# A change to a kernel

A Trainium2 kernel in Tile for eight cores. Each change is traced through the code before it is run; then its result is given, and at the end why.

## The inputs

From the reference program:

~~~python
D_MODEL = 2048
BATCH = 1
SEQ = 256
DEPTH = 1
GRID_W = 64
CTX_LEN = 256
N_MIXERS = 4
ALPHA = (2.0 * DEPTH) ** 0.25
BETA = (8.0 * DEPTH) ** -0.25
Q_BLOCK = 128
ROPE_THETA = 10000.0
LN_EPS = 1e-6
RMS_EPS = 1e-6
N_MOD = 6
HEAD_DIM = 128
GQA_HEADS = D_MODEL // HEAD_DIM
GQA_KV_HEADS = GQA_HEADS // 4
GQA_GROUP = GQA_HEADS // GQA_KV_HEADS
GQA_QKV = (GQA_HEADS + 2 * GQA_KV_HEADS) * HEAD_DIM
DIFF_HEADS = D_MODEL // (2 * HEAD_DIM)
POOL_WINDOWS = (2, 4, 8, 16)
POOL_GROUP = D_MODEL // len(POOL_WINDOWS)
N_GROUPS = 4
EXPERTS_PER_GROUP = 4
N_EXPERTS = N_GROUPS * EXPERTS_PER_GROUP
TOP_K = 2
EXPERT_FF = 3 * D_MODEL // 8
kernel_name = "hybrid_interleaved_diffusion_trunk"
_drawn_inputs = setup_float32
def setup_float32(seed: int = 0) -> dict:
    key = jax.random.key(0)
    ks = iter(jax.random.split(key, 32))
    d, L = D_MODEL, DEPTH
    nA, nB, nC, nD = _n_uses(0), _n_uses(1), _n_uses(2), _n_uses(3)
    def nrm(shape, std):
        return jax.random.normal(next(ks), shape, jnp.float32) * std
    return {
        'x': nrm((BATCH, SEQ, d), 1.0),
        'c': nrm((BATCH, d), 1.0),
        'ctx': nrm((BATCH, CTX_LEN, d), 1.0),
        'c_ctx': nrm((d,), 1.0),
        'mod_w': nrm((L, d, N_MOD * d), 0.5 * d ** -0.5),
        'mod_b': nrm((L, N_MOD * d), 0.02),
        'ln_g': 1.0 + nrm((L, 2, d), 0.05),
        'ln_b': nrm((L, 2, d), 0.02),
        'rt_grp_w': nrm((L, d, N_GROUPS), d ** -0.5),
        'rt_grp_b': nrm((L, N_GROUPS), 0.01),
        'rt_exp_w': nrm((L, d, N_EXPERTS), d ** -0.5),
        'rt_exp_b': nrm((L, N_EXPERTS), 0.01),
        'ex_w_gate': nrm((L, N_EXPERTS, d, EXPERT_FF), d ** -0.5),
        'ex_w_up': nrm((L, N_EXPERTS, d, EXPERT_FF), d ** -0.5),
        'ex_w_down': nrm((L, N_EXPERTS, EXPERT_FF, d), BETA * EXPERT_FF ** -0.5),
        'conv_in_w': nrm((nA, d, 3 * d), d ** -0.5),
        'conv_w': nrm((nA, 3, d), 3 ** -0.5),
        'conv_out_w': nrm((nA, d, d), BETA * d ** -0.5),
        'pool_w': nrm((nB, len(POOL_WINDOWS), POOL_GROUP, POOL_GROUP), BETA * POOL_GROUP ** -0.5),
        'pool_scale': 1.0 + nrm((nB, d), 0.1),
        'gqa_qkv_w': nrm((nC, d, GQA_QKV), d ** -0.5),
        'gqa_qk_norm': 1.0 + nrm((nC, 2, HEAD_DIM), 0.05),
        'gqa_out_w': nrm((nC, GQA_HEADS * HEAD_DIM, d), BETA * d ** -0.5),
        'diff_qkv_w': nrm((nD, d, 3 * d), d ** -0.5),
        'diff_lambda': nrm((nD, 4, HEAD_DIM), 0.1),
        'diff_subln': 1.0 + nrm((nD, 2 * HEAD_DIM), 0.05),
        'diff_out_w': nrm((nD, d, d), BETA * d ** -0.5),
    }
def setup_float32(seed=0):
    import zlib
    import numpy as np
    out = dict(_drawn_inputs(seed))
    spreads = {}
    factors = {'mod_b': 3.306, 'rt_grp_b': 64.0, 'rt_exp_b': 46.954}
    for name, (base, spread) in spreads.items():
        noise = np.random.default_rng([zlib.crc32(name.encode()), seed]).standard_normal(out[name].shape)
        drawn = base * np.exp(spread * noise) if base else spread * noise
        out[name] = __import__('jax').numpy.asarray(drawn.astype(out[name].dtype))
    for name, factor in factors.items():
        out[name] = (out[name] * factor).astype(out[name].dtype)
    return out
def setup_inputs():
    return {k: jnp.asarray(v).astype(jnp.bfloat16) for k, v in setup_float32(0).items()}
~~~

## The kernel

This version passes the check below. Parts that the changes do not touch are left out, as marked.

~~~python
from concourse import bass, mybir
ALPHA = 2.0 ** 0.25
EPS = 1e-6
ACT = mybir.ActivationFunctionType
ALU = mybir.AluOpType
AX = mybir.AxisListType
BF = mybir.dt.bfloat16
F32 = mybir.dt.float32
U32 = mybir.dt.uint32
CORES = ("core_a", "core_b", "hbm")
G = [list(range(8))]
KB = 1024
E = mybir.EngineType
ENG = (E.PE, E.DVE, E.Activation, E.Pool, E.SP)
def input_shard_spec():
    return {
        "c": (None, CORES),
        "mod_w": (None, CORES, None),
        "conv_w": (None, None, CORES),
        "conv_out_w": (None, CORES, None),
        "ex_w_gate": (None, CORES, None, None),
        "ex_w_up": (None, CORES, None, None),
        "ex_w_down": (None, CORES, None, None),
    }
def kernel(tc, ins, outs):
    nc = tc.nc
    out = outs[0]
    with (
        tc.sbuf_pool(name="big", bufs=1) as big,
        tc.sbuf_pool(name="sb", bufs=1) as sb,
        tc.psum_pool(name="ps", bufs=1) as psp,
        tc.manual_schedule(engines=set(ENG)),
    ):
        last = []
        def follow(d, before):
            tc.add_manual_dep(
                d.ins,
                before.ins.name,
                mybir.DependencyInfo(mybir.DependencyClass.Sync, mybir.DependencyReason.DATA),
                reason="pace",
            )
        def load(dst, src, after=()):
            n = dst.shape[1] // 2
            for h in (slice(0, n), slice(n, 2 * n)):
                d = nc.sync.dma_start(out=dst[:, h], in_=src[:, h])
                if len(last) >= 3:
                    follow(d, last[-3])
                for i in after:
                    follow(d, i)
                after = ()
                last.append(d)
        def at(name, shape, dt, kb):
            return big.tile(shape, dt, name=name, offset=int(kb * KB))
        allp_a = sb.tile([128, 8, 32], F32, name="allp_a")
        allp_b = sb.tile([128, 8, 32], F32, name="allp_b")
        allp_d = sb.tile([128, 8, 16], F32, name="allp_d")
        allp_c = sb.tile([128, 8, 16], F32, name="allp_c")
        recvb = sb.tile([128, 8, 16, 32], BF, name="recvb")
        h2a = sb.tile([128, 2, 2048], BF, name="h2a")
        comba = sb.tile([128, 2, 16], F32, name="comba")
        hgy = sb.tile([128, 8, 512], BF, name="hgy")
        send = sb.tile([128, 8, 16, 32], BF, name="send")
        x_sb = at("x_sb", [128, 2, 2048], BF, 0)
        m01 = [at(f"m01_{a}", [128, 4096], BF, 8 + 8 * a) for a in range(2)]
        win = [at(f"win{i}", [128, 16, 256], BF, 24 + 8 * i) for i in range(3)]
        wout = at("wout", [128, 2, 2048], BF, 136)
        rtg = at("rtg", [16, 128, 4], BF, 72)
        rte = at("rte", [16, 128, 16], BF, 73)
        gc = [at(f"gc{h}", [128, 256], F32, 80 + h) for h in range(2)]
        u = [at(f"u{h}", [128, 258], F32, 82 + 1.5 * h) for h in range(2)]
        y = at("y", [128, 2, 256], BF, 85)
        mrest = {i: at(f"m{i}", [128, 2, 2048], BF, kb) for i, kb in ((2, 144), (3, 152), (4, 72), (5, 80))}
        xT = at("xT", [128, 4096], BF, 48)
        hT = at("hT", [128, 4096], BF, 56)
        z1 = at("z1", [128, 16, 32], F32, 64)
        xn1 = at("xn1", [128, 16, 32], F32, 66)
        tmp1 = at("tmp1", [128, 16, 32], F32, 68)
        zz1 = at("zz1", [128, 16, 64], BF, 70)
        xTv = xT[:].rearrange("p (d t) -> p d t", d=16)
        hTv = hT[:].rearrange("p (d t) -> p d t", d=16)
        wg, wu, wd = {}, {}, {}
        for e, base in ((0, 88), (1, 0)):
            for f in range(3):
                wg[e, f] = at(f"wg{e}{f}", [128, 16, 256], BF, base + 16 * f)
                wu[e, f] = at(f"wu{e}{f}", [128, 16, 256], BF, base + 16 * f + 8)
            for q in range(4):
                wd[e, q] = at(f"wd{e}{q}", [128, 6, 512], BF, base + 48 + 6 * q)
        diag_g = at("diag_g", [128, 16, 128], BF, 72)
        Rr = at("Rr", [128, 2048], BF, 76)
        yg0 = at("yg0", [128, 2048], BF, 80)
        yg1 = [at(f"yg1_{i}", [128, 512], BF, 84 + i) for i in range(2)]
        acts = [at(f"act{f}", [128, 128], BF, 86 + 0.25 * f) for f in range(6)]
        rows1 = sb.tile([128, 128], BF, name="rows1")
        rows2 = sb.tile([128, 128], BF, name="rows2")
        nc.vector.memset(rows1[:], 0.0)
        nc.gpsimd.memset(rows2[:], 0.0)
        nc.scalar.dma_start(out=rows1[96:98, :], in_=ins["c"][0, :].rearrange("(a p) -> a p", p=128))
        nc.scalar.dma_start(out=rows1[0:96, :], in_=ins["mod_b"][0, :].rearrange("(a p) -> a p", p=128))
# ... lines 99 to 103 left out
        rtb = sb.tile([1, 20], BF, name="rtb")
# ... lines 105 to 109 left out
        pid_sp = nc.sync.partition_id()
        def load_win(i):
            load(
                win[i][:],
                ins["conv_in_w"][0, :, bass.ds(pid_sp * 256 + i * 2048, 256)].rearrange("(a p) f -> p a f", p=128),
            )
        def load_mod(i):
            load(mrest[i][:], ins["mod_w"][0, :, i * 2048 : (i + 1) * 2048].rearrange("(a p) f -> p a f", p=128))
        def load_g(e, f, after=()):
            load(wg[e, f][:], ins["ex_w_gate"][0, e, :, f * 256 : (f + 1) * 256].rearrange("(a p) f -> p a f", p=128), after)
        def load_u(e, f, after=()):
            load(wu[e, f][:], ins["ex_w_up"][0, e, :, f * 256 : (f + 1) * 256].rearrange("(a p) f -> p a f", p=128), after)
        def load_gu(e, f, after=()):
            load_g(e, f, after)
            load_u(e, f)
        def load_d(e, q):
            load(wd[e, q][:], ins["ex_w_down"][0, e, :, q * 512 : (q + 1) * 512].rearrange("(a p) f -> p a f", p=128))
        load_win(1)
# ... lines 128 to 132 left out
        ident = sb.tile([128, 128], BF, name="ident")
        upper = sb.tile([128, 128], BF, name="upper")
        ones = sb.tile([128, 128], BF, name="ones")
# ... lines 136 to 142 left out
        dmask = sb.tile([128, 32], F32, name="dmask")
        nc.vector.tensor_reduce(out=dmask[:], in_=ident[:].rearrange("p (q t) -> p t q", q=4), axis=AX.X, op=ALU.add)
        mean_w = sb.tile([128, 128], BF, name="mean_w")
        nc.vector.memset(mean_w[:], 1.0 / 2048)
        iota = sb.tile([128, 128], F32, name="iota")
        nc.gpsimd.iota(iota[:], pattern=[[1, 128]], base=0, channel_multiplier=0, allow_small_or_imprecise_dtypes=True)
        epst = sb.tile([128, 1], F32, name="epst")
        nc.gpsimd.memset(epst[:], EPS / ALPHA**2)
        junk = sb.tile([128, 4], F32, name="junk")
        pid_v = nc.vector.partition_id()
        pt = psp.tile([128, 128], BF, name="pt", tag="p0")
        nc.tensor.transpose(pt[:], rows1[:], ident[:])
        cols1 = sb.tile([128, 128], F32, name="cols1")
        nc.vector.tensor_copy(cols1[:], pt[:])
        s_act = sb.tile([128, 2], BF, name="s_act")
        nc.scalar.activation(s_act[:], cols1[:, 96:98], ACT.Silu)
        pt2 = psp.tile([128, 128], BF, name="pt2", tag="p1")
        nc.tensor.transpose(pt2[:], rows2[:], ident[:])
        cols2 = sb.tile([128, 128], F32, name="cols2")
# ... lines 162 to 167 left out
        ) as cc:
            sems = list(cc.sems)
            def gemv(ps, col, lhs):
                for a in range(2):
                    nc.tensor.matmul(ps[:, col : col + 1], lhsT=lhs(a), rhs=s_act[:, a : a + 1], start=(a == 0), stop=(a == 1))
            def scatter(src, dst, d0, d1):
                recv = sems.pop()
                inc = cc.remote_dma_broadcast_einops(
                    dst[:, :, d0:d1, :].rearrange("p r d t -> p r (d t)"),
                    src[:, :, d0:d1, :].rearrange("p r d t -> p r (d t)"),
                    remote_sem=recv,
                    rearrange="R p S f -> S p R f",
                )
                return recv, inc
            def send_mod(ps, n, name, allp):
                part = sb.tile([128, n], F32, name=f"part_{name}")
                nc.vector.tensor_copy(part[:], ps)
                recv = sems.pop()
                inc = cc.remote_dma_broadcast_einops(allp[:], part[:], remote_sem=recv, repeat="R p f -> S p R f")
                return recv, inc
            def recv_mod(h, n, name, bias, allp):
                res = sb.tile([128, n], F32, name=f"mod_{name}")
                cc.wait_inc(*h, acquire=[allp[:]])
                nc.vector.tensor_reduce(out=res[:], in_=allp[:].rearrange("p r f -> p f r"), axis=AX.X, op=ALU.add)
                nc.vector.tensor_tensor(out=res[:], in0=res[:], in1=bias, op=ALU.add)
                return res
            pm = psp.tile([128, 32], F32, name="pm", tag="p2")
# ... lines 195 to 197 left out
            rtw = sb.tile([128, 20, 16], BF, name="rtw")
            prt = psp.tile([128, 20, 16], BF, name="prt", tag="p6")
# ... lines 200 to 205 left out
            for k in range(8):
                px = psp.tile([128, 2, 256], BF, name=f"px{k}", tag=f"p{3 + k % 4}")
# ... lines 208 to 217 left out
            sc1 = sb.tile([128, 16], F32, name="sc1")
# ... lines 219 to 228 left out
            AB = xT[:, 0:1040].rearrange("p (d m) -> p d m", d=16)
# ... lines 230 to 232 left out
            for n, i in enumerate((1, 2, 0)):
                for h in range(2):
                    pc = psp.tile([128, 256], F32, name=f"pc{i}{h}", tag=f"p{2 * n + h}")
# ... lines 236 to 239 left out
                    if n == 1 and h == 0:
                        pm2 = psp.tile([128, 16], F32, name="pm2", tag="p7")
# ... lines 242 to 249 left out
                    elif i == 2:
                        nc.vector.tensor_tensor(out=u[h][:, 1:257], in0=pc[:], in1=gc[h][:], op=ALU.mult)
                        cw = [cols1[:, 98 + 2 * k + h : 99 + 2 * k + h] for k in range(3)]
                        nc.vector.tensor_scalar(gc[h][:], u[h][:, 0:256], cw[0], None, ALU.mult)
                        for k in (1, 2):
# ... lines 255 to 259 left out
            for k in range(8):
                po = psp.tile([128, 2, 256], F32, name=f"po{k}", tag=f"p{k % 7}")
# ... lines 262 to 269 left out
                for j in range(2):
# ... lines 271 to 273 left out
                    else:
                        nc.scalar.activation(dst[:, j], src[:, j], ACT.Copy, scale=m2[:, d : d + 1])
                    if k % 4 == 3 and j:
                        gate = ev
                if k == 3:
                    h_o = [scatter(send, recvb, 0, 8)]
                    pm34 = psp.tile([128, 32], F32, name="pm34", tag="p7")
                    for i in (3, 4):
                        for j in range(16):
                            gemv(pm34, (i - 3) * 16 + j, lambda a: mrest[i][:, a, j * 128 : (j + 1) * 128])
                    hb = send_mod(pm34[:], 32, "b", allp_b)
            h_o.append(scatter(send, recvb, 8, 16))
            load_u(0, 0, (gate,))
            load_gu(0, 1)
            load_mod(5)
            mod34 = recv_mod(hb, 32, "b", cols1[:, 48:80], allp_b)
            m3, m4 = mod34[:, 0:16], mod34[:, 16:32]
            A2 = sb.tile([128, 16], F32, name="A2")
            B2 = sb.tile([128, 16], F32, name="B2")
            nc.vector.scalar_tensor_tensor(out=A2[:], in0=m4, scalar=1.0, in1=g1, op0=ALU.add, op1=ALU.mult)
            nc.vector.scalar_tensor_tensor(out=B2[:], in0=m4, scalar=1.0, in1=b1, op0=ALU.add, op1=ALU.mult)
            nc.vector.tensor_tensor(out=B2[:], in0=B2[:], in1=m3, op=ALU.add)
            diag_a = xT[:, 2048:4096].rearrange("p (d m) -> p d m", d=16)
            R1 = hT[0:65, 2048:4096]
            nc.vector.tensor_copy(AB[:, :, 0], A2[:])
            nc.vector.tensor_copy(AB[:, :, 64], B2[:])
            for q in range(4):
                pR = psp.tile([65, 512], F32, name=f"pR{q}", tag=("p2", "p3", "p4", "p6")[q])
                for j in range(4):
                    nc.tensor.matmul(pR[:, j * 128 : (j + 1) * 128], lhsT=AB[:, 4 * q + j, :], rhs=ident[:], start=True, stop=True)
                if q % 2:
                    nc.vector.tensor_copy(R1[:, q * 512 : (q + 1) * 512], pR[:])
                else:
                    nc.scalar.copy(R1[:, q * 512 : (q + 1) * 512], pR[:])
            lgx = sb.tile([32, 16], F32, name="lgx")
            nc.gpsimd.memset(lgx[:], -3.0e38)
            for d in range(16):
                if d % 2:
                    nc.scalar.activation(diag_a[:, d, :], ident[:], ACT.Copy, scale=A2[:, d : d + 1])
                else:
                    nc.vector.tensor_scalar(diag_a[:, d, :], ident[:], A2[:, d : d + 1], None, ALU.mult)
            wAB = at("wAB", [128, 16, 41], F32, 66)
            ones_f = sb.tile([128, 32], F32, name="ones_f")
            nc.gpsimd.memset(ones_f[:], 1.0)
            nc.gpsimd.memset(wAB[:], 1.0 / 2048)
            rtwv = rtw[:].rearrange("p e d -> p d e")
            nc.gpsimd.tensor_tensor(out=wAB[:, :, 0:20], in0=rtwv, in1=A2[:].unsqueeze(2).broadcast_to([128, 16, 20]), op=ALU.mult)
            nc.gpsimd.tensor_tensor(out=wAB[:, :, 21:41], in0=rtwv, in1=B2[:].unsqueeze(2).broadcast_to([128, 16, 20]), op=ALU.mult)
            nc.scalar.activation(junk[:, 0:1], epst[:], ACT.Sqrt)
            def bc_t(v):
                return v.unsqueeze(2).broadcast_to([128, 16, 32])
            def bc_d(v):
                return v.unsqueeze(1).broadcast_to([128, 16, 32])
            pst = psp.tile([128, 64], F32, name="pst", tag="p1")
            pyt = [psp.tile([128, 256], F32, name=f"pyt{h}", tag=f"p{2 + h}") for h in range(2)]
            plg = psp.tile([32, 21], F32, name="plg", tag="p6")
            pz = [psp.tile([128, 256], F32, name=f"pz1{h}", tag=("p0", "p5")[h]) for h in range(2)]
            for h in range(2):
                sl = slice(8 * h, 8 * h + 8)
                cc.wait_inc(*h_o[h], acquire=[recvb[:, :, sl, :]])
                nc.tensor.matmul(pz[h][:], lhsT=ident[:], rhs=xo[:, sl, :].rearrange("p d t -> p (d t)"), start=True, stop=False)
                for r in range(8):
                    nc.tensor.matmul(
                        pz[h][:], lhsT=ident[:], rhs=recvb[:, r, sl, :].rearrange("p d t -> p (d t)"), start=False, stop=(r == 7)
                    )
                zv = pz[h][:].rearrange("p (d t) -> p d t", t=32)
                nc.scalar.copy(zz1[:, sl, 0:32], zv)
                nc.scalar.activation(zz1[:, sl, 32:64], zv, ACT.Square)
                nc.vector.tensor_copy(z1[:, sl, :], zv)
                if h == 0:
                    psa = psp.tile([32, 41], F32, name="psa", tag="p7")
                    for d in range(16):
                        nc.tensor.matmul(psa[:], lhsT=ones_f[:], rhs=wAB[:, d, :], start=(d == 0), stop=False, skip_group_check=True)
                    nc.tensor.matmul(
                        psa[:, 21:41], lhsT=ones[0:1, 0:32], rhs=rtb[:], start=False, stop=True, skip_group_check=True
                    )
                    sab = sb.tile([32, 41], F32, name="sab")
                    nc.vector.tensor_copy(sab[:], psa[:])
            for h in range(2):
                for d in range(8 * h, 8 * h + 8):
                    nc.tensor.matmul(pst[:], lhsT=mean_w[:], rhs=zz1[:, d, :], start=(d == 0), stop=(d == 15), skip_group_check=True)
                for d in range(8 * h, 8 * h + 8):
                    q, j = d // 4, d % 4
                    nc.tensor.matmul(
                        pyt[j // 2][32 * q : 32 * q + 32, (j % 2) * 128 : (j % 2 + 1) * 128], lhsT=zz1[:, d, 0:32], rhs=diag_a[:, d, :],
                        start=(j % 2 == 0), stop=False, tile_position=(0, 32 * q), skip_group_check=True,
                    )
            mu = sb.tile([128, 32], F32, name="mu")
            var = sb.tile([128, 32], F32, name="var")
            L1 = sb.tile([128, 32], BF, name="L1")
            rs1 = sb.tile([128, 1], F32, name="rs1")
            stdm = sb.tile([128, 32], F32, name="stdm")
# ... lines 366 to 368 left out
            nc.vector.tensor_scalar(var[:], var[:], 0.0, None, ALU.max)
            nc.scalar.activation(var[:], var[:], ACT.Sqrt, bias=epst[:])
            nc.vector.tensor_copy(L1[64:128, :], var[64:128, :])
            for h in range(2):
                for q in range(4):
                    nc.tensor.matmul(
                        pyt[h][32 * q : 32 * q + 32, :], lhsT=L1[0:65, :], rhs=R1[:, q * 512 + h * 256 : q * 512 + h * 256 + 256],
                        start=False, stop=True, tile_position=(0, 32 * q), skip_group_check=True,
                    )
            for d in range(16):
                nc.tensor.matmul(plg[:], lhsT=z1[:, d, :], rhs=wAB[:, d, 0:21], start=(d == 0), stop=(d == 15))
            nc.vector.tensor_tensor(out=stdm[:], in0=var[:], in1=dmask[:], op=ALU.mult)
            nc.vector.tensor_reduce(out=rs1[:], in_=stdm[:], axis=AX.X, op=ALU.add)
            nc.vector.reciprocal(rs1[:], rs1[:])
            h2t = hT[:, 0:512]
            nc.vector.tensor_scalar(h2t[:, 0:256], pyt[0][:], rs1[:], None, ALU.mult)
            nc.scalar.activation(h2t[:, 256:512], pyt[1][:], ACT.Copy, scale=rs1[:])
            nc.scalar.activation(junk[:, 1:2], epst[:], ACT.Silu)
            recv = sems.pop()
            inc = 0
            for q in range(4):
                for t in range(2):
                    inc += cc.remote_dma_broadcast_einops(
                        h2a[:, t, q * 512 : (q + 1) * 512], h2t[32 * q + 16 * t : 32 * q + 16 * t + 16, :], remote_sem=recv,
                        repeat="R p f -> S (R p) f",
                    )
            h_h2a = recv, inc
            pm5 = psp.tile([128, 16], F32, name="pm5", tag="p7")
            for j in range(16):
                gemv(pm5, j, lambda a: mrest[5][:, a, j * 128 : (j + 1) * 128])
            def warm(after, n):
                pw = psp.tile([128, 512], F32, name=f"pw_{after.ins.name}", tag="p7")
                for i in range(n):
                    mm = nc.tensor.matmul(pw[:], lhsT=ident[:], rhs=yg0[:, 0:512], start=True, stop=True)
                    if i == 0:
                        follow(mm, after)
            nc.gpsimd.memset(yg0[:], 0.0)
            pr = sb.tile([32, 20], F32, name="pr")
            nmu = sb.tile([32, 1], F32, name="nmu")
            nc.vector.scalar_tensor_tensor(out=nmu[:], in0=plg[:, 20:21], scalar=-1.0, in1=rs1[0:32, :], op0=ALU.mult, op1=ALU.mult)
            nc.vector.scalar_tensor_tensor(out=pr[:], in0=sab[:, 0:20], scalar=nmu[:], in1=sab[:, 21:41], op0=ALU.mult, op1=ALU.add)
            nc.vector.scalar_tensor_tensor(out=pr[:], in0=plg[:, 0:20], scalar=rs1[0:32, :], in1=pr[:], op0=ALU.mult, op1=ALU.add)
            nc.vector.tensor_copy(lgx[:, 0:4], pr[:, 0:4])
            mx = sb.tile([32, 8], F32, name="mx")
            ix = sb.tile([32, 8], U32, name="ix")
            ixf = sb.tile([32, 8], F32, name="ixf")
# ... lines 415 to 417 left out
            oh = sb.tile([32, 4], F32, name="oh")
            nc.vector.tensor_scalar(oh[:], iota[0:32, 0:4], ixf[:, 0:1], None, ALU.is_equal)
            nmx = sb.tile([32, 1], F32, name="nmx")
            nc.vector.tensor_scalar(nmx[:], mx[:, 0:1], -0.5, None, ALU.mult)
            th = sb.tile([32, 4], F32, name="th")
            nc.scalar.activation(th[:], lgx[:, 0:4], ACT.Tanh, bias=nmx[:], scale=0.5)
            lsel = sb.tile([32, 4, 4], F32, name="lsel")
# ... lines 425 to 428 left out
            mx2 = sb.tile([32, 8], F32, name="mx2")
            ix2 = sb.tile([32, 8], U32, name="ix2")
            ixf2 = sb.tile([32, 8], F32, name="ixf2")
            im = nc.vector.max(out=mx2[:], in_=lgx[:, 8:16])
            warm(im, 5)
            df = sb.tile([32, 1], F32, name="df")
            nc.vector.tensor_tensor(out=df[:], in0=mx2[:, 0:1], in1=mx2[:, 1:2], op=ALU.subtract)
            t2 = sb.tile([32, 1], F32, name="t2")
# ... lines 437 to 439 left out
            den = sb.tile([32, 4], F32, name="den")
            nc.vector.tensor_scalar(den[:], th[:], -1.0, 1.0, ALU.mult, ALU.add)
            nc.vector.reciprocal(den[:], den[:])
            pe = sb.tile([32, 4], F32, name="pe")
            nc.vector.scalar_tensor_tensor(out=pe[:], in0=th[:], scalar=1.0, in1=den[:], op0=ALU.add, op1=ALU.mult)
            pgs = sb.tile([32, 1], F32, name="pgs")
            nc.vector.tensor_reduce(out=pgs[:], in_=pe[:], axis=AX.X, op=ALU.add)
            nc.vector.reciprocal(pgs[:], pgs[:])
            w12 = sb.tile([32, 2], F32, name="w12")
# ... lines 449 to 451 left out
            wsel = sb.tile([32, 4], F32, name="wsel")
            wsel2 = sb.tile([32, 4], F32, name="wsel2")
# ... lines 454 to 456 left out
            comb = sb.tile([32, 4, 4], F32, name="comb")
            gate = nc.vector.tensor_tensor(
                out=comb[:], in0=oh[:].unsqueeze(2).broadcast_to([32, 4, 4]), in1=wsel[:].unsqueeze(1).broadcast_to([32, 4, 4]), op=ALU.mult
            )
            recv = sems.pop()
            inc = 0
            for t in range(2):
                inc += cc.remote_dma_broadcast_einops(
                    comba[:, t, :], comb[16 * t : 16 * t + 16].rearrange("p a b -> p (a b)"), remote_sem=recv, repeat="R p f -> S (R p) f"
                )
            hc = send_mod(pm5[:], 16, "c", allp_c)
            cc.wait_inc(*h_h2a, acquire=[h2a[:]])
            cc.wait_inc(recv, inc, acquire=[comba[:]])
            x2hi = sb.tile([128, 16, 32], BF, name="x2hi")
            x2lo = sb.tile([128, 16, 32], BF, name="x2lo")
            rsr = sb.tile([128, 32], F32, name="rsr")
            nc.vector.reciprocal(rsr[:], var[:])
            nc.vector.tensor_copy(mu[:], pst[:, 0:32])
            nc.gpsimd.tensor_tensor(out=xn1[:], in0=z1[:], in1=bc_d(mu[:]), op=ALU.subtract)
            nc.gpsimd.tensor_tensor(out=xn1[:], in0=xn1[:], in1=bc_d(rsr[:]), op=ALU.mult)
            nc.gpsimd.tensor_tensor(out=tmp1[:], in0=xn1[:], in1=bc_t(g1), op=ALU.mult)
            nc.gpsimd.tensor_tensor(out=tmp1[:], in0=tmp1[:], in1=bc_t(b1), op=ALU.add)
            nc.gpsimd.tensor_copy(x2hi[:], tmp1[:])
            nc.gpsimd.tensor_tensor(out=x2lo[:], in0=tmp1[:], in1=x2hi[:], op=ALU.subtract)
            load_gu(0, 2, (gate,))
            for q in range(4):
# ... lines 483 to 485 left out
            for q in range(4):
                load_d(1, q)
            nc.gpsimd.memset(Rr[:], 0.0)
            for d in range(16):
                nc.gpsimd.tensor_scalar(diag_g[:, d, :], ident[:], g2[:, d : d + 1], None, ALU.mult)
            cwt = sb.tile([128, 2, 2], F32, name="cwt")
            nc.vector.tensor_copy(cwt[:], comba[:, :, bass.ds(pid_v * 2, 2)])
            msk = sb.tile([128, 2, 2], BF, name="msk")
            nc.vector.tensor_scalar(msk[:], cwt[:], 0.0, None, ALU.is_gt)
            ppos = psp.tile([128, 2, 2], F32, name="ppos", tag="p5")
            nc.tensor.matmul(ppos[:, 0, :], lhsT=upper[:], rhs=msk[:, 0, :], start=True, stop=True)
            nc.tensor.matmul(ppos[:, 1, :], lhsT=ones[:], rhs=msk[:, 0, :], start=True, stop=False)
            nc.tensor.matmul(ppos[:, 1, :], lhsT=upper[:], rhs=msk[:, 1, :], start=False, stop=True)
            posm = sb.tile([128, 2, 2], F32, name="posm")
            nc.vector.tensor_scalar(posm[:], cwt[:], 0.0, -10000.0, ALU.is_gt, ALU.mult)
            nc.vector.scalar_tensor_tensor(out=posm[:], in0=posm[:], scalar=10000.0, in1=ppos[:], op0=ALU.add, op1=ALU.add)
            S = sb.tile([128, 2, 2, 128], BF, name="S")
            Sw = h2a[:, 1, 0:512].rearrange("p (t e c) -> p t e c", t=2, e=2)
            SwT = [sb.tile([128, 256], BF, name=f"SwT{e}") for e in range(2)]
            hg = hgy[:].rearrange("p r f -> p (r f)").rearrange("p (e d c) -> p e d c", e=2, d=16)
            def dispatch():
                for t in range(2):
                    for e in range(2):
                        nc.vector.tensor_scalar(S[:, t, e, :], iota[:], posm[:, t, e : e + 1], None, ALU.is_equal)
                for d2 in range(8):
                    pg = psp.tile([128, 2, 2, 128], F32, name=f"pgat{d2}", tag=f"p{d2 % 4}")
                    for j in range(2):
                        d = 2 * d2 + j
                        for t in range(2):
                            nc.tensor.matmul(
                                pg[:, j], lhsT=h2a[:, t, d * 128 : (d + 1) * 128], rhs=S[:, t], start=(t == 0), stop=(t == 1)
                            )
                    dst = hg[:, :, 2 * d2 : 2 * d2 + 2, :].rearrange("p e d c -> p d e c")
                    if d2 % 2:
                        nc.vector.tensor_copy(dst, pg[:])
                    else:
                        nc.scalar.copy(dst, pg[:])
            def weigh(transpose):
                for e in range(2):
                    if transpose:
                        ps = psp.tile([128, 256], BF, name=f"psw{e}", tag=f"p{e}")
                        for t in range(2):
                            nc.tensor.transpose(ps[:, t * 128 : (t + 1) * 128], Sw[:, t, e, :], ident[:])
                        nc.vector.tensor_copy(SwT[e][:], ps[:])
                    else:
                        for t in range(2):
                            nc.vector.tensor_scalar(
                                Sw[:, t, e, :], iota[:], posm[:, t, e : e + 1], cwt[:, t, e : e + 1], ALU.is_equal, ALU.mult
                            )
            def gate_up(e, middle=None):
                for f in range(6):
                    if middle and f in (1, 3):
                        middle(f == 3)
                    pgu = psp.tile([128, 2, 128], F32, name=f"pgu{e}{f}", tag=f"p{4 + f % 2}")
                    for i, w in enumerate((wg, wu)):
                        for k in range(16):
                            nc.tensor.matmul(
                                pgu[:, i, :], lhsT=w[e, f // 2][:, k, (f % 2) * 128 : (f % 2 + 1) * 128], rhs=hg[:, e, k, :],
                                start=(k == 0), stop=(k == 15),
                            )
                    sg = sb.tile([128, 128], F32, name="sg", tag="sg", bufs=2)
                    nc.scalar.activation(sg[:], pgu[:, 0, :], ACT.Silu)
                    nc.vector.tensor_tensor(out=acts[f][:], in0=sg[:], in1=pgu[:, 1, :], op=ALU.mult)
            def down(e, q, dst):
                for h in range(2):
                    pd = psp.tile([128, 256], F32, name=f"pd{e}{q}{h}", tag=f"p{6 + h}")
                    for f in range(6):
                        nc.tensor.matmul(
                            pd[:], lhsT=acts[f][:], rhs=wd[e, q][:, f, h * 256 : (h + 1) * 256], start=(f == 0), stop=(f == 5)
                        )
                    if h:
                        nc.scalar.copy(dst[:, 256:512], pd[:])
                    else:
                        nc.vector.tensor_copy(dst[:, 0:256], pd[:])
            dispatch()
            gate_up(0, weigh)
            for q in range(4):
                down(0, q, yg0[:, q * 512 : (q + 1) * 512])
            mod5 = recv_mod(hc, 16, "c", cols1[:, 80:96], allp_c)
            nc.vector.tensor_scalar(mod5[:], mod5[:], 1.0 / ALPHA, None, ALU.mult)
            nc.scalar.dma_start(out=Rr[0:1, :], in_=ins["ln_g"][0, 1:2, :])
            nc.scalar.dma_start(out=Rr[64:65, :], in_=ins["ln_b"][0, 1:2, :])
            gate_up(1)
            nc.scalar.activation(junk[:, 2:3], acts[5][:, 0:1], ACT.Sqrt, bias=epst[:], scale=0.0)
            zz = h2a[:, 0, 0:1024].rearrange("p (d f) -> p d f", d=16)
            st = psp.tile([128, 2, 32], F32, name="st", tag="p1")
            yps = [psp.tile([128, 256], F32, name=f"yps{h}", tag=f"p{4 * h}") for h in range(2)]
            def combine(q):
                for h in range(2):
                    pc = psp.tile([128, 2, 256], F32, name=f"pcm{q}{h}", tag=f"p{2 + h}")
                    for j in range(2):
                        jj = 2 * h + j
                        d = 4 * q + jj
                        nc.tensor.matmul(pc[:, j, :], lhsT=yg0[:, d * 128 : (d + 1) * 128], rhs=SwT[0][:], start=True, stop=False)
                        nc.tensor.matmul(
                            pc[:, j, :], lhsT=yg1[q % 2][:, jj * 128 : (jj + 1) * 128], rhs=SwT[1][:], start=False, stop=True
                        )
                    for j in range(2):
                        d = 4 * q + 2 * h + j
                        dst = send[:, :, d, :].rearrange("p r (t q) -> p t r q", t=2)
                        src = pc[:, j, :].rearrange("p (t r q) -> p t r q", t=2, q=16)
                        if h:
                            nc.vector.tensor_scalar(dst, src, mod5[:, d : d + 1], None, ALU.mult)
                        else:
                            nc.scalar.activation(dst, src, ACT.Copy, scale=mod5[:, d : d + 1])
                return scatter(send, recvb, 4 * q, 4 * q + 4)
            def reduce_piece(q):
                cc.wait_inc(*hq[q], acquire=[recvb[:, :, 4 * q : 4 * q + 4, :]])
                pzq = psp.tile([128, 128], F32, name=f"pz{q}", tag="p5")
                sl = slice(4 * q, 4 * q + 4)
                for n, part in enumerate((x2hi[:, sl, :], x2lo[:, sl, :])):
                    nc.tensor.matmul(pzq[:], lhsT=ident[:], rhs=part.rearrange("p d t -> p (d t)"), start=(n == 0), stop=False)
                for r in range(8):
                    nc.tensor.matmul(
                        pzq[:], lhsT=ident[:], rhs=recvb[:, r, sl, :].rearrange("p d t -> p (d t)"), start=False, stop=(r == 7)
                    )
                zv = pzq[:].rearrange("p (d t) -> p d t", t=32)
                nc.scalar.copy(zz[:, sl, 0:32], zv)
                nc.scalar.activation(zz[:, sl, 32:64], zv, ACT.Square)
            def stat_piece(q):
                for d in range(4 * q, 4 * q + 4):
                    first, lastd = d == 0, d == 15
                    nc.tensor.matmul(
                        st[:], lhsT=mean_w[:], rhs=zz[:, d, :].rearrange("p (a t) -> p a t", a=2), start=first, stop=lastd,
                        skip_group_check=True,
                    )
                for j in range(4):
                    nc.tensor.matmul(
                        yps[j // 2][32 * q : 32 * q + 32, (j % 2) * 128 : (j % 2 + 1) * 128], lhsT=zz[:, 4 * q + j, 0:32],
                        rhs=diag_g[:, 4 * q + j, :], start=(j % 2 == 0), stop=False, tile_position=(0, 32 * q), skip_group_check=True,
                    )
            hq = {}
            down(1, 0, yg1[0])
            for q in range(4):
                if q < 3:
                    down(1, q + 1, yg1[(q + 1) % 2])
                if q > 1:
                    stat_piece(q - 2)
                hq[q] = combine(q)
                if q:
                    reduce_piece(q - 1)
            stat_piece(2)
            reduce_piece(3)
            stat_piece(3)
            musq = sb.tile([128, 32], F32, name="musq")
            vr = sb.tile([128, 32], F32, name="vr")
            rstd = sb.tile([128, 1], F32, name="rstd")
            L = sb.tile([128, 32], BF, name="L")
            nc.scalar.activation(musq[:], st[:, 0, :], ACT.Square)
            nc.vector.tensor_tensor(out=vr[:], in0=st[:, 1, :], in1=musq[:], op=ALU.subtract)
            nc.vector.tensor_scalar(vr[:], vr[:], 0.0, None, ALU.max)
            nc.scalar.activation(vr[:], vr[:], ACT.Sqrt, bias=epst[:])
            nc.vector.tensor_scalar(L[0:64, :], st[0:64, 0, :], -1.0, None, ALU.mult)
            nc.vector.tensor_copy(L[64:128, :], vr[64:128, :])
# ... lines 640 to 642 left out
            for h in range(2):
                for q in range(4):
                    nc.tensor.matmul(
                        yps[h][32 * q : 32 * q + 32, :], lhsT=L[0:65, :], rhs=Rr[0:65, q * 512 + h * 256 : q * 512 + h * 256 + 256],
                        start=False, stop=True, tile_position=(0, 32 * q), skip_group_check=True,
                    )
            yo = h2a[:, 0, 1024:1536].rearrange("p (h f) -> p h f", h=2)
            ya = hgy[:].rearrange("p r f -> p (r f)").rearrange("p (h r f) -> p h r f", h=2, r=8)
            ov = out[0, :, :].rearrange("(r t) (q h f) -> h q t r f", t=32, q=4, h=2)
            nc.vector.tensor_scalar(yo[:, 0, :], yps[0][:], rstd[:], None, ALU.mult)
            nc.scalar.activation(yo[:, 1, :], yps[1][:], ACT.Copy, scale=rstd[:])
            ho = []
            for h in range(2):
                recv = sems.pop()
                inc = cc.remote_dma_broadcast_einops(ya[:, h], yo[:, h, :], remote_sem=recv, repeat="R p f -> S p R f")
                ho.append((recv, inc))
            for h in range(2):
                cc.wait_inc(*ho[h], acquire=[ya[:, h]])
                for q in range(4):
                    (nc.sync, nc.scalar)[q % 2].dma_start(out=ov[h, q], in_=ya[32 * q : 32 * q + 32, h])
~~~

## The check

Each version is built for the chip and then run in the instruction-level simulator with its race detector on. The run must end, and the outputs must be finite and agree with the reference within bounds. A version can fail by a data race, a semaphore race, a deadlock, NaN or inf, wrong values, a read of memory that it has not written, or a refusal by the build. The simulator fills memory that was never written with NaN and refuses most reads of bytes that still belong to an earlier tile. Tile gives a tile its slot at its first write; tiles of one tag take their slots in the order in which the code first writes them, while other ready work may be reordered; a deadlock over slots is found when the kernel is built.

## Change 1, to the kernel above

~~~diff
--- before.py
+++ after.py
@@ -56,7 +56,8 @@
         allp_d = sb.tile([128, 8, 16], F32, name="allp_d")
         allp_c = sb.tile([128, 8, 16], F32, name="allp_c")
         recvb = sb.tile([128, 8, 16, 32], BF, name="recvb")
-        h2a = sb.tile([128, 2, 2048], BF, name="h2a")
+        h2a = sb.tile([128, 8, 512], BF, name="h2a")
+        h2f = h2a[:].rearrange("p k f -> p (k f)")
         comba = sb.tile([128, 2, 16], F32, name="comba")
         hgy = sb.tile([128, 8, 512], BF, name="hgy")
         send = sb.tile([128, 8, 16, 32], BF, name="send")
@@ -286,6 +287,7 @@
             load_u(0, 0, (gate,))
             load_gu(0, 1)
             load_mod(5)
+            nc.scalar.activation(junk[:, 0:1], epst[:], ACT.Sqrt)
             mod34 = recv_mod(hb, 32, "b", cols1[:, 48:80], allp_b)
             m3, m4 = mod34[:, 0:16], mod34[:, 16:32]
             A2 = sb.tile([128, 16], F32, name="A2")
@@ -308,7 +310,7 @@
             lgx = sb.tile([32, 16], F32, name="lgx")
             nc.gpsimd.memset(lgx[:], -3.0e38)
             for d in range(16):
-                if d % 2:
+                if d % 3 == 2:
                     nc.scalar.activation(diag_a[:, d, :], ident[:], ACT.Copy, scale=A2[:, d : d + 1])
                 else:
                     nc.vector.tensor_scalar(diag_a[:, d, :], ident[:], A2[:, d : d + 1], None, ALU.mult)
@@ -319,7 +321,6 @@
             rtwv = rtw[:].rearrange("p e d -> p d e")
             nc.gpsimd.tensor_tensor(out=wAB[:, :, 0:20], in0=rtwv, in1=A2[:].unsqueeze(2).broadcast_to([128, 16, 20]), op=ALU.mult)
             nc.gpsimd.tensor_tensor(out=wAB[:, :, 21:41], in0=rtwv, in1=B2[:].unsqueeze(2).broadcast_to([128, 16, 20]), op=ALU.mult)
-            nc.scalar.activation(junk[:, 0:1], epst[:], ACT.Sqrt)
             def bc_t(v):
                 return v.unsqueeze(2).broadcast_to([128, 16, 32])
             def bc_d(v):
@@ -340,15 +341,6 @@
                 nc.scalar.copy(zz1[:, sl, 0:32], zv)
                 nc.scalar.activation(zz1[:, sl, 32:64], zv, ACT.Square)
                 nc.vector.tensor_copy(z1[:, sl, :], zv)
-                if h == 0:
-                    psa = psp.tile([32, 41], F32, name="psa", tag="p7")
-                    for d in range(16):
-                        nc.tensor.matmul(psa[:], lhsT=ones_f[:], rhs=wAB[:, d, :], start=(d == 0), stop=False, skip_group_check=True)
-                    nc.tensor.matmul(
-                        psa[:, 21:41], lhsT=ones[0:1, 0:32], rhs=rtb[:], start=False, stop=True, skip_group_check=True
-                    )
-                    sab = sb.tile([32, 41], F32, name="sab")
-                    nc.vector.tensor_copy(sab[:], psa[:])
             for h in range(2):
                 for d in range(8 * h, 8 * h + 8):
                     nc.tensor.matmul(pst[:], lhsT=mean_w[:], rhs=zz1[:, d, :], start=(d == 0), stop=(d == 15), skip_group_check=True)
@@ -377,33 +369,33 @@
                     )
             for d in range(16):
                 nc.tensor.matmul(plg[:], lhsT=z1[:, d, :], rhs=wAB[:, d, 0:21], start=(d == 0), stop=(d == 15))
+            psa = psp.tile([32, 41], F32, name="psa", tag="p7")
+            for d in range(16):
+                nc.tensor.matmul(psa[:], lhsT=ones_f[:], rhs=wAB[:, d, :], start=(d == 0), stop=False, skip_group_check=True)
+            nc.tensor.matmul(
+                psa[:, 21:41], lhsT=ones[0:1, 0:32], rhs=rtb[:], start=False, stop=True, skip_group_check=True
+            )
             nc.vector.tensor_tensor(out=stdm[:], in0=var[:], in1=dmask[:], op=ALU.mult)
             nc.vector.tensor_reduce(out=rs1[:], in_=stdm[:], axis=AX.X, op=ALU.add)
             nc.vector.reciprocal(rs1[:], rs1[:])
-            h2t = hT[:, 0:512]
+            h2t = at("h2t", [128, 512], BF, 1)
             nc.vector.tensor_scalar(h2t[:, 0:256], pyt[0][:], rs1[:], None, ALU.mult)
             nc.scalar.activation(h2t[:, 256:512], pyt[1][:], ACT.Copy, scale=rs1[:])
             nc.scalar.activation(junk[:, 1:2], epst[:], ACT.Silu)
             recv = sems.pop()
             inc = 0
-            for q in range(4):
-                for t in range(2):
-                    inc += cc.remote_dma_broadcast_einops(
-                        h2a[:, t, q * 512 : (q + 1) * 512], h2t[32 * q + 16 * t : 32 * q + 16 * t + 16, :], remote_sem=recv,
-                        repeat="R p f -> S (R p) f",
-                    )
+            h2q = h2t[:].rearrange_multi_partition("(k l) f -> k l f", k=8)
+            inc = cc.remote_dma_broadcast_einops(h2a[:], h2q, remote_sem=recv, repeat="R k l f -> S (R l) k f")
             h_h2a = recv, inc
-            pm5 = psp.tile([128, 16], F32, name="pm5", tag="p7")
-            for j in range(16):
-                gemv(pm5, j, lambda a: mrest[5][:, a, j * 128 : (j + 1) * 128])
             def warm(after, n):
-                pw = psp.tile([128, 512], F32, name=f"pw_{after.ins.name}", tag="p7")
+                pw = psp.tile([128, 512], F32, name=f"pw_{after.ins.name}", tag="p0")
                 for i in range(n):
-                    mm = nc.tensor.matmul(pw[:], lhsT=ident[:], rhs=yg0[:, 0:512], start=True, stop=True)
+                    mm = nc.tensor.matmul(pw[:], lhsT=ident[:], rhs=xT[:, 2048:2560], start=True, stop=True)
                     if i == 0:
                         follow(mm, after)
-            nc.gpsimd.memset(yg0[:], 0.0)
             pr = sb.tile([32, 20], F32, name="pr")
+            sab = sb.tile([32, 41], F32, name="sab")
+            nc.vector.tensor_copy(sab[:], psa[:])
             nmu = sb.tile([32, 1], F32, name="nmu")
             nc.vector.scalar_tensor_tensor(out=nmu[:], in0=plg[:, 20:21], scalar=-1.0, in1=rs1[0:32, :], op0=ALU.mult, op1=ALU.mult)
             nc.vector.scalar_tensor_tensor(out=pr[:], in0=sab[:, 0:20], scalar=nmu[:], in1=sab[:, 21:41], op0=ALU.mult, op1=ALU.add)
@@ -464,7 +456,6 @@
                 inc += cc.remote_dma_broadcast_einops(
                     comba[:, t, :], comb[16 * t : 16 * t + 16].rearrange("p a b -> p (a b)"), remote_sem=recv, repeat="R p f -> S (R p) f"
                 )
-            hc = send_mod(pm5[:], 16, "c", allp_c)
             cc.wait_inc(*h_h2a, acquire=[h2a[:]])
             cc.wait_inc(recv, inc, acquire=[comba[:]])
             x2hi = sb.tile([128, 16, 32], BF, name="x2hi")
@@ -500,7 +491,7 @@
             nc.vector.tensor_scalar(posm[:], cwt[:], 0.0, -10000.0, ALU.is_gt, ALU.mult)
             nc.vector.scalar_tensor_tensor(out=posm[:], in0=posm[:], scalar=10000.0, in1=ppos[:], op0=ALU.add, op1=ALU.add)
             S = sb.tile([128, 2, 2, 128], BF, name="S")
-            Sw = h2a[:, 1, 0:512].rearrange("p (t e c) -> p t e c", t=2, e=2)
+            Sw = h2f[:, 2048:2560].rearrange("p (t e c) -> p t e c", t=2, e=2)
             SwT = [sb.tile([128, 256], BF, name=f"SwT{e}") for e in range(2)]
             hg = hgy[:].rearrange("p r f -> p (r f)").rearrange("p (e d c) -> p e d c", e=2, d=16)
             def dispatch():
@@ -513,7 +504,7 @@
                         d = 2 * d2 + j
                         for t in range(2):
                             nc.tensor.matmul(
-                                pg[:, j], lhsT=h2a[:, t, d * 128 : (d + 1) * 128], rhs=S[:, t], start=(t == 0), stop=(t == 1)
+                                pg[:, j], lhsT=h2a[:, d // 4 * 2 + t, d % 4 * 128 : d % 4 * 128 + 128], rhs=S[:, t], start=(t == 0), stop=(t == 1)
                             )
                     dst = hg[:, :, 2 * d2 : 2 * d2 + 2, :].rearrange("p e d c -> p d e c")
                     if d2 % 2:
@@ -532,10 +523,18 @@
                             nc.vector.tensor_scalar(
                                 Sw[:, t, e, :], iota[:], posm[:, t, e : e + 1], cwt[:, t, e : e + 1], ALU.is_equal, ALU.mult
                             )
+            def mod_c():
+                pm5 = psp.tile([128, 16], F32, name="pm5", tag="p2")
+                for j in range(16):
+                    gemv(pm5, j, lambda a: mrest[5][:, a, j * 128 : (j + 1) * 128])
+                hm["c"] = send_mod(pm5[:], 16, "c", allp_c)
+            hm = {}
             def gate_up(e, middle=None):
                 for f in range(6):
                     if middle and f in (1, 3):
                         middle(f == 3)
+                    if middle and f == 4:
+                        mod_c()
                     pgu = psp.tile([128, 2, 128], F32, name=f"pgu{e}{f}", tag=f"p{4 + f % 2}")
                     for i, w in enumerate((wg, wu)):
                         for k in range(16):
@@ -561,13 +560,13 @@
             gate_up(0, weigh)
             for q in range(4):
                 down(0, q, yg0[:, q * 512 : (q + 1) * 512])
-            mod5 = recv_mod(hc, 16, "c", cols1[:, 80:96], allp_c)
+            mod5 = recv_mod(hm["c"], 16, "c", cols1[:, 80:96], allp_c)
             nc.vector.tensor_scalar(mod5[:], mod5[:], 1.0 / ALPHA, None, ALU.mult)
             nc.scalar.dma_start(out=Rr[0:1, :], in_=ins["ln_g"][0, 1:2, :])
             nc.scalar.dma_start(out=Rr[64:65, :], in_=ins["ln_b"][0, 1:2, :])
             gate_up(1)
             nc.scalar.activation(junk[:, 2:3], acts[5][:, 0:1], ACT.Sqrt, bias=epst[:], scale=0.0)
-            zz = h2a[:, 0, 0:1024].rearrange("p (d f) -> p d f", d=16)
+            zz = h2f[:, 0:1024].rearrange("p (d f) -> p d f", d=16)
             st = psp.tile([128, 2, 32], F32, name="st", tag="p1")
             yps = [psp.tile([128, 256], F32, name=f"yps{h}", tag=f"p{4 * h}") for h in range(2)]
             def combine(q):
@@ -616,14 +615,18 @@
                     )
             hq = {}
             down(1, 0, yg1[0])
-            for q in range(4):
-                if q < 3:
-                    down(1, q + 1, yg1[(q + 1) % 2])
-                if q > 1:
-                    stat_piece(q - 2)
-                hq[q] = combine(q)
-                if q:
-                    reduce_piece(q - 1)
+            down(1, 1, yg1[1])
+            hq[0] = combine(0)
+            down(1, 2, yg1[0])
+            hq[1] = combine(1)
+            reduce_piece(0)
+            down(1, 3, yg1[1])
+            stat_piece(0)
+            hq[2] = combine(2)
+            reduce_piece(1)
+            hq[3] = combine(3)
+            stat_piece(1)
+            reduce_piece(2)
             stat_piece(2)
             reduce_piece(3)
             stat_piece(3)
@@ -646,7 +649,7 @@
                         yps[h][32 * q : 32 * q + 32, :], lhsT=L[0:65, :], rhs=Rr[0:65, q * 512 + h * 256 : q * 512 + h * 256 + 256],
                         start=False, stop=True, tile_position=(0, 32 * q), skip_group_check=True,
                     )
-            yo = h2a[:, 0, 1024:1536].rearrange("p (h f) -> p h f", h=2)
+            yo = h2f[:, 1024:1536].rearrange("p (h f) -> p h f", h=2)
             ya = hgy[:].rearrange("p r f -> p (r f)").rearrange("p (h r f) -> p h r f", h=2, r=8)
             ov = out[0, :, :].rearrange("(r t) (q h f) -> h q t r f", t=32, q=4, h=2)
             nc.vector.tensor_scalar(yo[:, 0, :], yps[0][:], rstd[:], None, ALU.mult)
~~~

### Trace

Step 1. The hunks in diff order.
- h2a becomes [128, 8, 512] (8 KiB per partition as before), with a flat view h2f.
- The Sqrt warm-up on junk[:, 0:1] moves ahead of recv_mod "b".
- The diag_a split becomes d % 3 == 2 on ScalarE, the rest on VectorE.
- psa (tag p7) moves after the plg matmuls; sab is copied later.
- h2t leaves hT for its own tile at 1 KiB in big. Eight broadcasts become one, over a multi-partition view.
- pm5 leaves tag p7 and its old place; warm uses tag p0 and reads xT[:, 2048:2560]; the memset of yg0 goes.
- hc = send_mod(...) goes; mod_c() holds the 16 gemvs and the send, on tag p2, called inside gate_up(0) at f == 4.
- Sw, zz, yo and the dispatch lhsT are re-indexed.
- The final down/combine/reduce loop is unrolled in another order.

Step 2. Does the new h2a layout match its readers? The view "(k l) f -> k l f" with k=8 makes partition 16k + l. Formerly partition 32q + 16t + l went to h2a[:, t, q*512...]; now k = 2q + t. Dispatch reads `h2a[:, d // 4 * 2 + t, d % 4 * 128 : ...]`: d=0, t=0 gives k=0, columns 0:128; d=7, t=1 gives k=3, columns 384:512; d=15, t=1 gives k=7, columns 384:512. These agree with q = d // 4. The receive partition is (R l) = 16R + l, as before. One semaphore is popped and `inc` is the single call's return, so `h_h2a = recv, inc` carries the whole count.

Step 3. The aliases inside h2a. Sw was h2a[:, 1, 0:512], flat 2048:2560; zz was flat 0:1024; yo was flat 1024:1536. The h2f slices name the same elements. Sw is written by weigh(False) at f=1, after dispatch has read h2a, and it is the same tile, so the dependency is tracked.

Step 4. h2t at 1 KiB: 512 bf16 is 1024 bytes, so 1 to 2 KiB. That lies in x_sb (0 to 8) and wg[1,0] (0 to 8). Its first write follows the pyt matmuls. The x_sb readers that are printed or implied come earlier; the px transposes' lines are left out. The printed expert-1 loads come after the gate; the load of wg[1,0] itself is in left-out lines. Nothing printed breaks this.

Step 5. psa after plg. The p7 order is pm34, psa, then pd. wAB spans 66 KiB plus 16*41*4 = 2624 bytes, to about 68.6, over xn1 (66 to 68) and the start of tmp1 (68). The psa matmuls still precede the GpSimd write `out=xn1[:]` in the code, so wAB's last reader comes before the bytes change hands. `sab` is copied before its first use in `nmu`. The final psa matmul names columns 21:41 with start=False, and those columns were written by the start=True matmul at d=0, so it accumulates.

Step 6. warm reads xT[:, 2048:2560], which is diag_a d = 0 to 3, all four written by the new split (d=2 on ScalarE, the rest on VectorE). These bytes are at 52 to 53 KiB, inside wd[1,0] (48 to 54), whose load is written after the gate; the warm calls printed come before. p0 was pz[0], whose readers (two ScalarE ops and one VectorE copy) are earlier. The first pw is followed by pgat0 on p0. This is in order.

Step 7. mod_c. Does mrest[5] survive until f == 4 of gate_up(0)? The table gives (5, 80): shape [128, 2, 2048] in bf16 is 8192 bytes, so 80 to 88 KiB. Row a=0 is 80 to 84 and row a=1 is 84 to 88. Other tiles on those bytes are yg0 (80 to 84), yg1 (84 to 86) and acts[f] at 86 + 0.25 f, 256 bytes each, 86 to 87.5. acts[0] covers a=1, columns 1024 to 1151; acts[3] ends at column 1535.

In the earlier code the gemvs stood before `nc.gpsimd.memset(yg0[:], 0.0)` and before any acts write. Now gate_up(0, weigh) runs:
- f=0: pgu00 on p4, 32 matmuls, Silu, then `nc.vector.tensor_tensor(out=acts[f][:], ...)` writes acts[0] at 86 KiB.
- f=1: weigh(False), pgu01 on p5, acts[1].
- f=2: pgu02 on p4, acts[2].
- f=3: weigh(True), pgu03 on p5, acts[3].
- f=4: mod_c, 32 matmuls on `mrest[5][:, a, j * 128 : (j + 1) * 128]`. For a=1, j=8 the columns are 1024 to 1151, exactly acts[0]'s bytes; j=9, 10 and 11 meet acts[1] to acts[3].

So acts[0] is first written while mrest[5] still has readers to come.

Step 8. How does that conflict show? acts[0] gets its place at its first write, and that place is released by mrest[5] only after all of mrest[5]'s accessors, the gemvs in mod_c included. So the VectorE write of acts[0] waits for the matmuls of mod_c. On TensorE, those stand behind pgu02. pgu02 is on tag p4, bufs=1, and cannot start until pgu00 is released; pgu00's last reader is `in1=pgu[:, 1, :]`, the very acts[0] write. The chain is: acts[0] write, mod_c gemvs, pgu02 matmuls, pgu00's release, acts[0] write. It closes on itself.

Step 9. Could the gemvs be moved ahead to break it? `tc.manual_schedule(engines=set(ENG))` names all five engines, PE and DVE among them, so the written order appears to hold on each queue; the Trainium skill says that matmuls start and complete in program order. If the builder instead let acts[0] take the bytes early, the gemvs would read bytes of another tile, a refusal or wrong mod5 values. No printed line moves mrest[5] elsewhere, and load_mod(5) still fills `mrest[i]`.

Step 10. The rest briefly. pm5 on p2 comes between pgat6 and pcm00. hm["c"] is set in gate_up(0) before recv_mod reads it. gate_up(1) passes no middle, so mod_c runs once. In the tail, yg1[0] is rewritten by down(1, 2) after combine(0), and yg1[1] by down(1, 3) after combine(1). Each reduce_piece(q) follows hq[q], and each stat_piece(q) follows reduce_piece(q); d=0 is still first and d=15 last on st. These hold.

Step 11. Weighing. The re-indexing, psa, warm and tail changes trace through. The deferred read of mrest[5] conflicts with acts[0] to acts[3] on every schedule that keeps the written order. The slot wait is met first, when the kernel is built, as a cycle among VectorE, TensorE and the p4 bank; a read of another tile's bytes is the less likely form. The forecast is a deadlock.

Verdict before the run: it deadlocks (chance of passing: 4 in 100).

### Result

The version deadlocked.

~~~text
concourse.bass_interp.DeadlockException: Deadlock detected!
Tile act0_163 (needed by I-1100, InstTensorTensor from kernel.py::547) is waiting for a slot of tag 'offset=88064 bytes=256 bufs=1 align_bytes=32' of pool 'big' (bufs=1); live tiles on the bytes of that tag's free slots: m5_131.
Tile pgu02_1141 (needed by I-1142, InstMatmult from kernel.py::541) is waiting for a slot of tag 'p4' of pool 'ps' (bufs=1); all of that tag's slots are held by pgu00_1065.
If the tiles on a line above must be live at the same time, raise bufs= for their tag or give some of them another tag.
If tiles on the same bytes must be live at the same time, give one of them other bytes, for example with offset= or a larger ring window.
Core 0, ins I-1101, InstTensorScalarPtr from kernel.py::523 deadlocked waiting for instruction I-1100, InstTensorTensor from kernel.py::547 to start in instruction I-1101
Core 0, ins I-1102, InstTensorScalarPtr from kernel.py::523 deadlocked waiting for instruction I-1101, InstTensorScalarPtr from kernel.py::523 to start in instruction I-1102
Core 0, ins I-1103, InstTensorScalarPtr from kernel.py::523 deadlocked waiting for instruction I-1102, InstTensorScalarPtr from kernel.py::523 to start in instruction I-1103
Core 0, ins I-1140, InstTensorTensor from kernel.py::547 deadlocked waiting for instruction I-1104, InstTensorScalarPtr from kernel.py::523 to start in instruction I-1140
Core 0, ins I-1143, InstMatmult from kernel.py::541 deadlocked waiting for instruction I-1142, InstMatmult from kernel.py::541 to start in instruction I-1143
Core 0, ins I-1144, InstMatmult from kernel.py::541 deadlocked waiting for instruction I-1143, InstMatmult from kernel.py::541 to start in instruction I-1144
Core 0, ins I-1147, InstMatmult from kernel.py::541 de
~~~

## Trying a fix

Steps 7 and 8 found this. `act0_163` waits at 88064 bytes (86 KiB) for `m5_131`; `pgu02_1141` waits on `p4` for `pgu00_1065`. The message is cut after I-1147. The last `mrest[5]` read must precede the `acts[0]` write on TensorE, which `f == 0` supplies without needing new SBUF bytes.

~~~diff
--- before.py
+++ after.py
@@ -534,5 +534,5 @@
                     if middle and f in (1, 3):
                         middle(f == 3)
-                    if middle and f == 4:
+                    if middle and f == 0:
                         mod_c()
                     pgu = psp.tile([128, 2, 128], F32, name=f"pgu{e}{f}", tag=f"p{4 + f % 2}")
~~~

The 32 gemvs then stand before pgu00, so m5 can be released without pgu02 and the acts[0] write has nothing later to wait for. On p2, pm5 follows pgat6, which ScalarE copies out earlier; the part_c copy precedes acts[0] on VectorE. The send stays behind the router. The remaining risk is a fault that the deadlock hid: the single h2a broadcast, h2t over x_sb, or left-out lines. That risk looks small. Chance of passing: 88 in 100.

The patched version passed the check.

The pass confirms that the wait no longer closes; the patched version was not run on a chip. The patch cures the fault for the check and gives up having `mod_c()` behind the first four blocks of `gate_up(0, weigh)`. "Must precede the `acts[0]` write on TensorE" needs care: that write is on VectorE. "The 32 gemvs" is miscounted: `mod_c()` calls `gemv` 16 times, and each call issues two matmuls, 32 in all. By the printed order, `mod_c()` written at f == 1 or f == 2, ahead of `pgu02`, should also break the cycle; no run tried it.

## Why change 1 failed

The deciding rule comes from the message and the check's text: a tile gets its place at its first write, and not while a live tile holds the bytes. That the written order holds is read from `tc.manual_schedule(engines=set(ENG))`.

Before the change, the gemvs stood right after the h2t broadcasts, before the `yg0` memset and any `acts` write, and that protected these lines.

On a chip. The build stops while the instructions are being ordered, so no program exists and nothing reaches a chip.

The trace in hindsight. The cause was right too: steps 7 and 8 hold and decide the case. Step 5 is false at "The p7 order is pm34, psa, then pd": the printed `pm2` also has tag p7 and comes first, which changes nothing. Step 5 is also false at "its first use in `nmu`": the `nmu` line reads `plg` and `rs1`, and `sab` is first read in the next line, which writes `pr`; the copy still precedes it. Step 7's list of other tiles on 80 to 88 KiB leaves out `gc`, `u` and `y`, which the code also places there; they likely belong to the convolution written before `load_mod(5)`, though part of it is left out, so the conflict with `acts` is the same. Step 4 rested on left-out lines for the x_sb reads and the load of `wg[1, 0]`. Step 9's alternative, gemvs reading another tile's bytes, was a guess; the result settles it, since the write waited. The doubts about h2t's place, `psa`, the warm reads and the tail are settled as far as the check goes, because the patched version keeps those edits and passed.

To carry over. When the last reads of a fixed-offset tile are moved later, list every tile on its bytes and check that none is first written before those reads in the written order. Where one is, follow what those reads wait for, through engine order and slots (here the single-buffer PSUM tag of a matmul in between), to see whether the wait closes on itself.
